# A change to a kernel

A Trainium2 kernel in raw Bass. Each change is traced through the code before it is run; then its result is given, and at the end why.

## The inputs

From the reference program:

~~~python
D_MODEL = 1024
BATCH = 1
SEQ = 512
DEPTH = 1
CTX_LEN = 256
GRID_W = 64
D_MIX = D_MODEL
D_CONV = D_MIX // 2
D_RWKV = D_MIX - D_CONV
RWKV_HEAD = 64
RWKV_HEADS = D_RWKV // RWKV_HEAD
W_LORA = 64
A_LORA = 64
G_LORA = 128
N_DIR = 2
D_FF = ((8 * D_MODEL // 3 + 127) // 128) * 128
PROJ = 3 * D_CONV + 3 * D_RWKV + W_LORA + A_LORA + G_LORA
RMS_EPS = 1e-6
GN_EPS = 64e-5
DECAY_SCALE = math.exp(-0.5)
MIX_WIDTH = D_MODEL
HG_HEADS = 4
HG_DK = 128
HG_DV = 128
HG_KEY_WIDTH = HG_HEADS * HG_DK
HG_VAL_WIDTH = HG_HEADS * HG_DV
HG_CHUNK = 64
ATT_HEADS = 8
ATT_KV_HEADS = 2
ATT_GROUP = ATT_HEADS // ATT_KV_HEADS
ATT_HD = 64
ATT_Q_WIDTH = ATT_HEADS * ATT_HD
ATT_KV_WIDTH = ATT_KV_HEADS * ATT_HD
WINDOW = 128
ATT_BLOCK = 128
HG_COLS = 2 * HG_KEY_WIDTH + 2 * HG_VAL_WIDTH
ATT_COLS = ATT_Q_WIDTH + 2 * ATT_KV_WIDTH
IN_COLS = HG_COLS + ATT_COLS
D_FF_2 = 2816
CONV_W = 3
EPS = 1e-6
_drawn_inputs = setup_inputs
def setup_inputs(seed=0):
    out = dict(first_inputs(seed))
    for name, value in second_inputs(seed + 1).items():
        if name != "x":
            out[name + "_2"] = value
    return out
def setup_inputs(seed=0):
    import zlib
    import numpy as np
    out = dict(_drawn_inputs(seed))
    spreads = {}
    factors = {'ctx': 3.706,
     'c_ctx': 8.0,
     'rw_w_up': 3.573,
     'rw_k_k': 8.0,
     'rw_k_a': 5.677,
     'rw_ln_g': 3.886,
     'rw_ln_b': 8.0,
     'ffn_conv_b': 8.0,
     'b_attn_2': 3.978,
     'hg_norm_w_2': 5.973,
     'sinks_2': 8.0,
     'norm_ffn_w_2': 3.902,
     'conv_b_2': 5.795,
     'final_norm_w_2': 2.865}
    for name, (base, spread) in spreads.items():
        noise = np.random.default_rng([zlib.crc32(name.encode()), seed]).standard_normal(out[name].shape)
        drawn = base * np.exp(spread * noise) if base else spread * noise
        out[name] = __import__('jax').numpy.asarray(drawn.astype(out[name].dtype))
    for name, factor in factors.items():
        out[name] = (out[name] * factor).astype(out[name].dtype)
    return out
~~~

## The kernel

This version passes the check below. Parts that the changes do not touch are left out, as marked.

~~~python
from contextlib import ExitStack
import numpy as np
import concourse.bass as bass
from concourse import mybir
F32 = mybir.dt.float32
F32R = mybir.dt.float32r
U32 = mybir.dt.uint32
ALU = mybir.AluOpType
ACT = mybir.ActivationFunctionType
AX = mybir.AxisListType
P = 128
D = 1024
KB = D // P
# ... lines 14 to 39 left out
for _name, _w in (("n1", KB), ("n2", KB), ("fin", KB), ("cs", 2 * KB), ("adab", 6 * KB), ("conva", 3 * 4),
                  ("wa0", 2 * 8), ("kk", 4), ("ka", 4), ("rk", 4), ("lng", 4), ("lnb", 4), ("fcw", FB * 10),
                  ("nmix", KB), ("nffn", KB), ("batt", 6), ("lb", 8), ("hgn", 1), ("sinks", NQ),
                  ("cw2", FB * 4), ("fin2", KB)):
# ... lines 44 to 79 left out
        before, upto = (t < s, t <= s) if d == 0 else (t > s, t >= s)
# ... lines 81 to 139 left out
def two_blocks(nc, xT, ctxT, vec, con, band, w8, w11, lora, gup, outT):
    with ExitStack() as ctx:
# ... lines 142 to 147 left out
        banks = [ctx.enter_context(nc.psum_tensor(f"bank{b}", [P, 512], F32)) for b in range(8)]
# ... lines 149 to 167 left out
        hf = overlay("hf", at_h, F32, KB, TX)
# ... lines 169 to 211 left out
        def vcol(name, *shape):
            o, w = VEC[name]
            a = v[:, o:o + w]
            if not shape:
                return a
            names = " ".join(f"d{i}" for i in range(len(shape)))
            return a.rearrange(f"p ({names}) -> p {names}", **{f"d{i}": n for i, n in enumerate(shape)})
# ... lines 219 to 350 left out
        sem("silu_c", "ada_row", "ada_turned", "mod", "squares", "square_sum", "mean_sq", "root", "root_mm", "sq_acc", "normed")
# ... lines 352 to 360 left out
        sem("pads_clean", "gate_in", "first_tap", "conv", "silu", "val_free")
# ... lines 362 to 417 left out
        bank = [banks[0:4], banks[4:8]]
# ... lines 419 to 429 left out
        def _(sp):
            def load(g, i, src, at, used):
                if used is not None:
                    sp.wait_ge(s[used[0]], used[1])
# ... lines 434 to 439 left out
                sp.dma_start(to, ap).then_inc(s[f"slot_in{g % 2}"], 16)
            def load_stage(name, src, at, begun=0):
# ... lines 442 to 445 left out
                if n > 3:
                    with sp.Fori(1, n // 2) as i:
# ... lines 448 to 457 left out
            def load_paced(g, at, m, u):
                sp.wait_ge(s["product"], DONE[g - 2])
                to = ring[:, g % 2, :].rearrange("p (c n) -> p c n", c=2)
                for e in range(PARTS):
                    step, l = pace(m, u, e)
                    sp.wait_ge(s[("nx_mm0", "dx_mm0")[l % 2]], 5 * step + l // 2 - 1)
                    c, half = e // 2, slice(KB * P // 2 * (e % 2), KB * P // 2 * (e % 2 + 1))
                    sp.dma_start(to[:, c, half], w8[2 * at + c][:, half]).then_inc(s[f"slot_in{g % 2}"], 16)
            sp.dma_start(v[:, :], vec).then_inc(s["vec_in"], 16)
            def load_ada(first, last):
                for g in range(first, last):
                    sp.dma_start(ada_w[g].rearrange("p e k m -> p e (k m)"),
                                 w8[0:2 * KB].rearrange("(e k) p n -> p e k n", e=2)[:, :, g]).then_inc(s[f"ada_in{g}"], 16)
            sp.dma_start(k_[:, 0:NFIRST], con[:, 0:NFIRST]).then_inc(s["con_in"], 16)
            sp.dma_start(x[:, :, :], xT).then_inc(s["x_in"], 16)
            load_ada(0, 1)
            load(FIRST, 0, w8, 8, None)
            load_ada(1, KB)
            sp.dma_start(ctx_sb, ctxT).then_inc(s["ctx_in"], 16)
            load_stage("W_IN", w8, 8, 1)
            sp.dma_start(k_[:, NFIRST:NCON], con[:, NFIRST:NCON]).then_inc(s["masks_in"], 16)
            sp.wait_ge(s["product"], DONE[SLOT["W_IN"] - 1])
            for k, r in enumerate(HALVES):
                for d in range(2):
                    sp.dma_start(up[d][r].rearrange("p j t -> p (j t)"),
                                 lora[r].rearrange("p (d k n) -> p d k n", d=2, k=2)[:, d, k]).then_inc(s["lora_in"], 16)
            load_stage("W_INB", w8, 16)
            load_stage("W_INC", w8, 17)
            g = SLOT["ADA2"]
            for u in range(2):
                load(g + u, 0, w8, 21 + u, FREED[g + u - 2])
            for m in range(8):
                for u in range(2):
                    g = PACED[2 * m + u]
                    load_paced(g, 21 + g - SLOT["ADA2"], m, u)
            sp.wait_ge(s["bh0"], 2 * NCC)
            sp.dma_start(gup_sb, gup).then_inc(s["lora_in"], 16)
            load_stage("W_OUT", w8, 37, 2)
            load_stage("UP1", w8, 41)
            load_stage("DOWN1", w11, 0)
            for n, slot in enumerate((2, 3, 0, 1, 4, 5, 10, 8, 9, 6, 7)):
                g = SLOT["W_IN2"] + n
                load(g, 0, w8, 63 + slot, FREED[g - 2])
                if n == 3:
                    sp.dma_start(band_sb, band[:, 1, :]).then_inc(s["masks_in"], 16)
                    sp.dma_start(k_[:, AT_LEVEL:AT_LEVEL + NLEVEL], con[:, NCON:]).then_inc(s["masks_in"], 16)
# ... lines 504 to 511 stand in the diff
        def _(pe):
            mm = nc.tensor.matmul
            def narrow(out, w, moving, **flags):
                for c in range(0, P, 32):
                    last = mm(out[c:c + 32], w[:, c:c + 32], moving, tile_position=(0, c), **flags)
                return last
            def ada_rows(w, out):
                for k in range(2):
                    for q in range(4):
                        last = mm(out[32 * q:32 * q + 32, :].rearrange("r (c m) -> r c m", c=2), siluc[:, 2 * q + k, :],
                                  w[:, :, 2 * q + k, :], start=k == 0, stop=k == 1, tile_position=(0, 32 * q))
                last.then_inc(s["product"], 1)
            def ada_sums(g):
                pe.wait_ge(s["ada_row"], g + 1)
                for e in range(2):
                    at = 2 * P * (g % 2) + P * e
                    last = narrow(banks[4 + g % 4][:, 2 * P + 2 * e:2 * P + 2 * e + 2], ada_row[:, g // 2, at:at + P], quarters,
                                  start=True, stop=True)
                last.then_inc(s["ada_turned"], 1)
            def sum_squares(sq, sums, count, first=0):
                for k in range(first, KB):
                    pe.wait_ge(s["squares"], count + k + 1)
                    last = blocks_summed(sums, sq[:, k, :], k == first, k == KB - 1 and not first)
                return last
            def blocks_summed(sums, src, first, last):
                for b, to in enumerate(sums):
                    ins = narrow(to, src[:, P * b:P * b + P], ones[:, 0:1], start=first, stop=last)
                return ins
            def sum_rest(acc, count):
                pe.wait_ge(s["sq_acc"], 1 + count)
                blocks_summed(sums_a, acc, True, False)
            def sum_last(sq, count):
                pe.wait_ge(s["squares"], count)
                blocks_summed(sums_a, sq, False, True).then_inc(s["square_sum"], 1)
            def root_spread(bank, at, blocks=4):
                for b in range(blocks):
                    last = nc.tensor.transpose(bank[:, P * b:P * b + P], st[:, at + b:at + b + 1].broadcast_to([P, P]), ident)
                last.then_inc(s["root_mm"], 1)
            def of_block(a, k):
                return a[k // 4][:, k % 4, :] if isinstance(a, list) else a[:, k, :]
            def split_product(out, w, n, hi, lo, k0, first, last, when=None, second=None):
                for k in range(n):
                    if when is not None:
# ... lines 555 to 561 left out
            def paired_block(outs, ws, hi, lo, normed, k, parted=True):
                pe.wait_ge(s["normed"], normed + k + 1)
# ... lines 564 to 571 left out
            def paired_product(outs, ws, hi, lo, normed):
                for k in range(KB):
                    paired_block(outs, ws, hi, lo, normed, k)
# ... lines 575 to 577 left out
            def stage(name, prods, taken, normed=None, before_last=None, base=0, begun=False, between=None, freed=None):
# ... lines 579 to 581 left out
                def body(i, u):
# ... lines 583 to 585 left out
                    if start and u == 0 and normed is not None:
# ... lines 587 to 589 left out
                        paired_product([banks[c][:, 0:t] for c, (_, _, t) in enumerate(prods)], w_of[name],
                                       *prods[0][1], normed)
# ... lines 592 to 626 left out
            def ffn_up(name, used, normed, beside=()):
                n0 = PIECE[name]
                def body(i, u):
                    if isinstance(i, int) and i == 0 and u == 0 and not beside:
                        pe.wait_ge(s["w_lo"], n0 + 2)
                        paired_product([banks[c][:, :] for c in range(2)], w_up, hf_hi, hf_lo, normed)
                        return
                    for c in range(2):
# ... lines 635 to 642 left out
                        split_product(banks[2 * u + c][:, :], w_up[c], KB, hf_hi, hf_lo, 0, True, True,
                                      ("normed", normed) if first else None, second)
# ... lines 645 to 674 left out
            pe.wait_ge(s["silu_c"], 1)
# ... lines 676 to 681 left out
            root_spread(banks[2], 0)
# ... lines 683 to 693 left out
            def context_root():
                pe.wait_ge(s["root"], 2)
                root_spread(banks[6], 4, TC // P)
            stage("W_IN", [(0, hx, TX), (1, hx, TX)], 0, begun=True, between=context_root)
            pe.wait_ge(s["normed"], 2 * KB)
# ... lines 699 to 1086 left out
            sum_last(hf[:, KB - 1, :], 3 * KB)
            unread(3, ycv[0], 2)
            pe.wait_ge(s["root"], 3)
            root_spread(banks[4], 0)
# ... lines 1091 to 1098 left out
            sum_last(hf[:, KB - 1, :], 5 * KB - 1)
# ... lines 1100 to 1106 left out
            root_spread(banks[4], 4)
            root_spread(banks[5], 0)
# ... lines 1109 to 1270 left out
            def out2_begun(first, last):
                for n in range(first, last):
# ... lines 1273 to 1275 left out
                    else:
                        pe.wait_ge(s["normed"], 6 * KB + n - 2 + 1)
# ... lines 1278 to 1292 left out
            pe.wait_ge(s["normed"], 6 * KB)
# ... lines 1294 to 1324 left out
            attended(1)
            in2(20)
            weights_turned(2)
            weights_turned(3)
            outputs(2)
            outputs(3)
            scores2(4)
            scores2(5)
            attended(2)
            output_sums()
            in2(21)
            weights_turned(4)
            attended(3)
            roots_spread(0)
            roots_spread(1)
            roots_spread(2)
            scores2(6)
            roots_spread(3)
            weights_turned(5)
            attended(4)
            scores2(7)
            attended(5)
            pe.wait_ge(s["w_lo"], PIECE["W_OUT2"] + 2)
            out2_begun(0, 2)
            weights_turned(6)
            out2_begun(2, 3)
            weights_turned(7)
            attended(6)
            out2_begun(3, 4)
            attended(7)
            out2_begun(4, KB)
            pe.wait_ge(s["a_o"], 8)
            stage("W_OUT2", [(c, (mx_hi, mx_lo), TX) for c in range(2)], 73, base=2, begun=True)
            def sums_up2():
                sum_rest(acc_out, 4)
                sum_last(sq_out2[:, KB - 1, :], 6 * KB)
            def root_up2():
                pe.wait_ge(s["root"], 5)
                root_spread(banks[4], 0)
            pe.wait_ge(s["taken"], 80)
            ffn_up("UP2", FB, 7 * KB - 2, (sums_up2, root_up2))
            ffn_down("DOWN2", 81, FB)
            sum_rest(acc_down[0], 5)
# ... lines 1368 to 1373 stand in the diff
            steps = Steps(se, "act_step")
            se.wait_ge(s["vec_in"], 16)
            se.wait_ge(s["silu_pad"], 1)
            act_f(siluc[:, :, 0:2], vcol("cs", KB, 2), ACT.Silu).then_inc(s["silu_c"], 1)
            def squares(src, to, after=None):
                for k in range(KB):
                    if after:
                        se.wait_ge(s[after[0]], after[1] + k + 1)
                    act_f(to[:, k, :], src[:, k, :], ACT.Square).then_inc(s["squares"], 1)
            roots = [0]
            def root(r):
                roots[0] += 1
                se.wait_ge(s["mean_sq"], roots[0])
                act_f(r, r, ACT.Sqrt).then_inc(s["root"], 1)
            def high(w, g, blocks, at, used, i, step):
                slot_ready(se, g, i)
                se.wait_ge(s["product"], used + step * i)
                act_f(w[:, 0], slot_view(g)[:, at:at + blocks, :], ACT.Copy).then_inc(s["w_hi"], 1)
            def split_up(name, i, u, c):
                p0 = DONE[SLOT[name] - 1]
                used = p0 if isinstance(i, int) and i == 0 and u == 0 else p0 + 2 * u - 2 + c + 1
                high(w_of[name][c], SLOT[name] + u, KB, c * KB, used, i, 4)
            def part_high(name):
                g = SLOT[name] + 1
                slot_ready(se, g, 0)
                se.wait_ge(s["pair_half"], PARTED[name] + 1)
                act_f(w_of[name][0][:, 0, HALF_K[0]], slot_view(g)[:, HALF_K[0], :], ACT.Copy).then_inc(s["w_part"], 1)
            def rest_high(name):
                g = SLOT[name] + 1
                se.wait_ge(s["product"], DONE[SLOT[name] - 1] + 1)
                act_f(w_of[name][0][:, 0, HALF_K[1]], slot_view(g)[:, HALF_K[1], :], ACT.Copy).then_inc(s["w_hi"], 1)
            def split_down(name, i, m, half):
                p0 = DONE[SLOT[name] - 1]
                start = isinstance(i, int) and i == 0 and m == 0
                g = SLOT[name] + 2 * m + half
                slot_ready(se, g, 2 * i)
                if not (start and half == 0):
                    se.wait_ge(s["product"], p0 if start else p0 + 2 * m + half - 1 + 4 * i)
                act_f(w_down[half][:, 0], slot_view(g, HALF), ACT.Copy).then_inc(s["w_hi"], 1)
            def split_first(name):
                for c in range(2):
                    split_up(name, 0, 0, c)
            split_n = [0]
            def squares_split(name, taken, to, gain=None, then=None, ahead=None):
                part_high(name)
                for j in range(4):
                    for c in range(2):
# ... lines 1421 to 1430 left out
                        if gain is not None:
                            act_f(hf_hi[:, m, :], x[:, m, :], ACT.Copy, scale=gain[:, m:m + 1]).then_inc(s["h_hi"], 1)
                        act_f(to[:, m, :], x[:, m, :], ACT.Square).then_inc(s["squares"], 1)
            split_n = [0]
            def split_input(to, src, ready, count):
                for k, (a, b) in enumerate(zip(to, src)):
                    se.wait_ge(s[ready], count + k + 1)
                    act_f(a, b, ACT.Copy).then_inc(s["h_hi"], 1)
            def split_normed(shift, to=hf_hi, src=hf):
                for k in range(KB):
                    se.wait_ge(s["h_f"], split_n[0] + k + 1)
                    bias = 0.0 if shift is None else shift[:, k:k + 1]
                    act_f(to[:, k, :], src[:, k, :], ACT.Copy if shift is None else ACT.Identity,
# ... lines 1444 to 1449 left out
            def modulation_row(g):
                se.wait_ge(s["product"], g + 1)
                at = 2 * P * (g % 2)
                act_f(ada_row[:, g // 2, at:at + 2 * P], banks[4 + g % 4][:, 0:2 * P],
                      ACT.Copy).then_inc(s["ada_row"], 1)
# ... lines 1455 to 1469 left out
            def take(to, bank, product, **kw):
                se.wait_ge(s["product"], product)
                act_f(to, bank, ACT.Copy, **kw).then_inc(s["taken"], 1)
# ... lines 1473 to 1505 left out
            def key_squares(j):
                act_f(kk_sq[:, j, :], kT[:, j, :], ACT.Square, scale=vcol("kk")[:, j:j + 1]).then_inc(s["head_sq"], 1)
# ... lines 1508 to 1521 left out
            gate_bias = vcol("wa0", 2, 2, NJ)
# ... lines 1523 to 1541 left out
            def update_in(n, d):
# ... lines 1543 to 1545 left out
                act_f(scans[d].gu, four(bank[d][3], 0, L), ACT.Copy, scale=-1.0).then_inc(s[f"gu{d}"], 1)
            def update_out(n, d):
# ... lines 1548 to 1551 left out
                for e, r in enumerate(HALVES):
                    act_f(values(d, n)[r, 1 - e], four(bank[d][3], NJ * L, L)[r], ACT.Copy).then_inc(s[f"gu{d}"], 1)
            def state_padded(n, d):
# ... lines 1555 to 1559 left out
                for e, r in enumerate(HALVES):
                    act_f(state_pad[d][r, e], scans[d].S[r, n % 2], ACT.Copy).then_inc(s[f"Sp{d}"], 1)
            def decay_exps(q):
                if q >= NC:
                    return
                for d, sc in enumerate(scans):
# ... lines 1566 to 1570 left out
                    act_f(sc.pe[:, :, at:at + L], sc.cum[q % 2], ACT.Exp, scale=-DECAY).then_inc(s[f"pe{d}"], 1)
                    act_f(sc.plast[:, q % 4, :], sc.cum[q % 2][:, :, end], ACT.Exp, scale=-DECAY).then_inc(s[f"pe{d}"], 1)
                for d, sc in enumerate(scans):
                    done("pe", d, 2 * q + 2)
                    act_f(sc.cum[q % 2], sc.cum[q % 2], ACT.Exp, scale=DECAY).then_inc(s[f"einv{d}"], 1)
            def tok_out(m, d):
# ... lines 1577 to 1580 left out
                act_f(scans[d].tok.rearrange("p j e t -> p (j e t)"), bank[d][1][:, :], ACT.Copy).then_inc(s[f"tok{d}"], 1)
            def first_result(n, d):
# ... lines 1583 to 1586 left out
                act_f(y_sum[:, :, at:at + L], four(bank[d][0], 0, L), ACT.Copy).then_inc(s[f"y_out{d}"], 1)
            def late_values(c):
# ... lines 1589 to 1591 left out
                act_f((v_c[:, c + 1] if c + 1 < NCC else v_x[:, c + 1 - NCC])[r, 1], turned[r, 1],
                      ACT.Copy).then_inc(s["val_out"], 1)
            def keys_in(q):
# ... lines 1595 to 1598 left out
                for d in range(2):
                    done("cum", d, q)
                    done("kd", d, q)
                    for j in range(NJ):
                        ins = act_f(keys_made(d, q)[:, j, :], gates[:, d, 1, place(d, q) // L, j, :], ACT.Identity,
                                    scale=vcol("ka")[:, j:j + 1], bias=unka[:, j:j + 1])
# ... lines 1605 to 1610 left out
            def ada_row_out(n):
# ... lines 1612 to 1614 left out
                act_f(ada_row2.rearrange("p m t -> p (m t)"), banks[0][:, :], ACT.Copy).then_inc(s["ada_row"], 1)
# ... lines 1616 to 1655 left out
            for n in range(NCC - 2, NC - 1):
# ... lines 1657 to 1660 left out
                if n == NC - 2:
# ... lines 1662 to 1664 left out
                    for j in range(4):
                        act_f(ycv[0][:, j, :], y_conv[:, j, :], ACT.Copy).then_inc(s["h_hi"], 1)
# ... lines 1667 to 1681 left out
            for j in range(NJ):
                se.wait_ge(s["gate_bonus"], j + 1)
                act_f(gate_gain[:, j, :], gate_banks[j][:, :], ACT.Copy,
                      scale=vcol("lng")[:, j:j + 1]).then_inc(s["gate_gain"], 1)
# ... lines 1686 to 1696 left out
            squares_split("W_OUT", 35, hf, ahead="UP1")
# ... lines 1698 to 1701 left out
            def ffn(first, up, down, taken, name):
# ... lines 1703 to 1706 left out
                def first_tap(i, u):
# ... lines 1708 to 1711 left out
                    act_f(conv[u].rearrange("p (y x) -> p y x", y=GRID_H), pad[u][:, 0:GRID_H, 0:GRID_W], ACT.Identity,
                          scale=tap_w[u][:, 0:1], bias=tap_w[u][:, 9:10]).then_inc(s["first_tap"], 1)
                def gate_in(i, u):
                    f0 = VEC["fcw"][0] + 10 * (2 * i + u)
                    act_f(tap_w[u], v[:, bass.ds(f0, 10)], ACT.Copy).then_inc(s["first_tap"], 1)
                    se.wait_ge(s["product"], p0 + 4 * i + 2 * u + 1)
                    act_f(pad[u][:, 1:1 + GRID_H, 1:1 + GRID_W],
                          banks[2 * u][:, :].rearrange("p (y x) -> p y x", y=GRID_H),
                          ACT.Copy).then_inc(s["gate_in"], 1)
                def body(i, u, last=False):
# ... lines 1722 to 1736 left out
                    if not (start and u == 0):
                        j = 2 * i + u - 1
                        act_f(act_high(j), silu[1 - u], ACT.Copy).then_inc(s["act_hi"], 1)
# ... lines 1740 to 1748 left out
                    if last:
                        act_f(act_high(FB - 1), silu[u], ACT.Copy).then_inc(s["act_hi"], 1)
                se.wait_ge(s["pads_clean"], 2 * name)
# ... lines 1752 to 1758 left out
                def tile(i, m, last=False):
# ... lines 1760 to 1766 left out
                    act_f(hf[:, mt, :], x[:, mt, :], ACT.Square).then_inc(s["squares"], 1)
                    if name == 1:
                        act_f(hf_b[:, mt, :], x[:, mt, :], ACT.Square,
                              scale=vcol("fin")[:, mt]).then_inc(s["squares"], 1)
# ... lines 1771 to 1785 left out
            def taken2(t):
# ... lines 1787 to 1790 left out
                bank, bias = banks[t % 2][:, :], vcol("batt")
# ... lines 1792 to 1794 left out
                elif t < 8:
                    ins = act_f(qh[:, t - 4, :], bank, ACT.Copy, scale=HC ** -0.5)
                elif t < 12:
                    ins = act_f(vv[:, t - 8, :], bank, ACT.Copy)
# ... lines 1799 to 1802 left out
                else:
                    ins = act_f(g2[:, t - 18, :], bank, ACT.Copy)
# ... lines 1805 to 1808 left out
            def values_out(hd):
                se.wait_ge(s["h_v_mm"], hd + 1)
                act_f(v_tok2[:, hd, :], banks[4 + hd][:, :], ACT.Copy).then_inc(s["h_v"], 1)
            def keys_out(hd):
                se.wait_ge(s["h_k_mm"], hd + 1)
                act_f(k_tok2[:, hd, :], banks[2 + hd % 2][:, :], ACT.Copy).then_inc(s["h_k"], 1)
            def outputs_out(hd):
                se.wait_ge(s["h_o_mm"], hd + 1)
                act_f(sqg[:, hd, :], banks[2 + hd % 2][:, :], ACT.Square).then_inc(s["head_sq"], 1)
                act_f(og[:, hd, :], banks[2 + hd % 2][:, :], ACT.Copy).then_inc(s["h_o"], 1)
# ... lines 1819 to 1825 left out
            def weights_out(u):
# ... lines 1827 to 1830 left out
                for g in range(2):
                    bank = banks[4 + 2 * (u % 2) + g][:, :]
                    src = bank.rearrange("p (a c t) -> p a c t", a=2, c=2)
                    if first:
                        ins = act_f(pT[u % 2][:, g, :, 1, :], src[:, :, 1, :], ACT.Copy)
                    else:
                        ins = act_f(pT[u % 2][:, g].rearrange("p a c t -> p (a c t)"), bank, ACT.Copy)
                    ins.then_inc(s["a_t"], 1)
            def attended_out(u):
                i, jj = u % NB, u // NB
                se.wait_ge(s["a_o_mm"], u + 1)
                act_f(aq[:, 2 * jj:2 * jj + 2, HC * i:HC * i + HC],
                      banks[u % 2][:, 0:2 * HC].rearrange("p (a t) -> p a t", a=2), ACT.Copy).then_inc(s["a_o"], 1)
            def out_piece_high(c):
# ... lines 1845 to 1847 left out
                act_f(w_out2[c][:, 0], slot_view(g)[:, c * KB:c * KB + KB, :], ACT.Copy).then_inc(s["w_hi"], 1)
            def mixed_high(k, src, ready, count):
                se.wait_ge(s[ready], count)
                act_f(mx_hi[:, k, :], src, ACT.Copy).then_inc(s["h_hi"], 1)
# ... lines 1852 to 1883 left out
            for p in range(0, P, HD):
                act_f(rows[p:p + LOW, :, p + LOW:p + HD], blocks16(banks[2][p:p + LOW, :], LOW),
                      ACT.Copy).then_inc(s["h_t"], 1)
            se.wait_ge(s["h_s"], 6)
            for p in range(0, P, LOW):
                act_f(rows[p:p + LOW, :, p:p + LOW], blocks16(diag[p:p + LOW, :], LOW), ACT.Copy).then_inc(s["h_t"], 1)
# ... lines 1890 to 1892 left out
            act_f(vat.rearrange("p n t -> p (n t)"), banks[4][:, :], ACT.Copy).then_inc(s["a_v"], 1)
            se.wait_ge(s["h_mm"], 8)
            for c in range(2):
                act_f(rows[0:HD, 8 * c:8 * c + 8, HD:HC], blocks16(banks[2 + c][0:HD, :], HD),
                      ACT.Copy).then_inc(s["h_t"], 1)
# ... lines 1898 to 1908 left out
            weights_out(1)
            attended_out(0)
            softmax(2)
            taken2(19)
            outputs_out(0)
            outputs_out(1)
            attended_out(1)
            softmax(3)
            taken2(20)
            weights_out(2)
            weights_out(3)
            outputs_out(2)
            outputs_out(3)
            out_piece_high(0)
            attended_out(2)
            softmax(4)
            out_piece_high(1)
            softmax(5)
            se.wait_ge(s["head_rec"], 3)
            act_f(st2, st2, ACT.Sqrt).then_inc(s["head_root"], 1)
            taken2(21)
            weights_out(4)
            attended_out(3)
            for hd in range(NH):
                act_f(g2[:, hd, :], g2[:, hd, :], ACT.Silu).then_inc(s["g_silu"], 1)
            weights_out(5)
            for k in (4, 5):
                mixed_high(k, aq[:, k - 4, :], "a_o", 4)
            softmax(6)
            mixed_high(0, og[:, 0, :], "mix2", 1)
            softmax(7)
            attended_out(4)
            attended_out(5)
            weights_out(6)
            mixed_high(1, og[:, 1, :], "mix2", 2)
            weights_out(7)
            attended_out(6)
            mixed_high(2, og[:, 2, :], "mix2", 3)
            mixed_high(3, og[:, 3, :], "mix2", 6)
            attended_out(7)
            for k in (6, 7):
                mixed_high(k, aq[:, k - 4, :], "a_o", 8)
            squares_split("W_OUT2", 73, sq_out2, vcol("nffn"), "UP2")
            split_up("UP2", 0, 1, 0)
# ... lines 1953 to 1958 stand in the diff
            pool.wait_ge(s["ctx_in"], 16)
            pool.wait_ge(s["mean_sq"], 1)
            for k in range(KB):
                nc.gpsimd.tensor_tensor(hc[:, k, :], ctx_sb[:, k, :], ctx_sb[:, k, :], ALU.mult).then_inc(s["squares"], 1)
            pool.wait_ge(s["con_in"], 16)
            pool.wait_ge(s["masks_in"], 16)
            pool.wait_ge(s["product"], DONE[SLOT["ADA2"] - 1])
            for d, sc in enumerate(scans):
                nc.gpsimd.memset(sc.S, 0.0).then_inc(s["presets"], 1)
                nc.gpsimd.memset(sc.w6, 0.0).then_inc(s["presets"], 1)
                nc.gpsimd.memset(sc.pe[:, :, (L if d else 0):(L if d else 0) + 1], 1.0).then_inc(s["presets"], 1)
                nc.gpsimd.tensor_tensor(sc.Y1, ident[:, 0:L].unsqueeze(1).broadcast_to([P, NJ, L]),
                                        ident[:, L:P].unsqueeze(1).broadcast_to([P, NJ, L]),
                                        ALU.add).then_inc(s["presets"], 1)
            def done(name, d, count):
                if count > 0:
                    pool.wait_ge(s[f"{name}{d}"], count)
            steps = Steps(pool, "pool_step")
            def times(to, a, b, name, d):
                nc.gpsimd.tensor_tensor(to, a, b, ALU.mult).then_inc(s[f"{name}{d}"], 1)
            def erase_keys(q, d):
                at, a = place(d, q), gates[:, d, 1, place(d, q) // L]
                done("kd", d, q + 1)
                steps.do(nc.gpsimd.tensor_tensor(a, a, kk[:, :, at:at + L], ALU.mult))
            def write_keys(q, d):
                at = place(d, q)
                done("kd", d, q + 1)
                steps.do(nc.gpsimd.tensor_tensor(keys_made(d, q), keys_made(d, q), kT[:, :, at:at + L], ALU.mult))
            def undecayed(q):
                if q == NCC:
                    pool.wait_ge(s["gate"], 4 + 4 * NJ)
                for d in range(2):
                    erase_keys(q, d)
                    write_keys(q, d)
            def rows_decayed(q, d):
                sc, at = scans[d], place(d, q)
                done("pe", d, 2 * q + 1)
                done("gu_mm", d, 2 * (q - 3) + 1)
                times(sc.ktrt[:, q % 3, :, 0:L], kk[:, :, at:at + L], sc.pe[:, :, d:d + L], "kt", d)
            def results_decayed(q, d):
                sc, at = scans[d], place(d, q) - TC
                done("y_mm", d, q - 3 - NCC + 1)
                times(sc.ktrt[:, q % 3, :, L:2 * L], rT[:, :, at:at + L], sc.pe[:, :, 1 - d:1 - d + L], "rt", d)
            def erase_decayed(q, d, e):
# ... lines 2003 to 2047 left out
            pool.wait_ge(s["mixed"], NJ)
            for a in pad:
                nc.gpsimd.memset(a, 0.0).then_inc(s["pads_clean"], 1)
            def accumulate(pairs, base):
                n = len(pairs)
                for k in range(1, KB - 1):
                    pool.wait_ge(s["squares"], base + n * (k + 1))
                    for e, (acc, sq) in enumerate(pairs):
                        if k > 1:
                            steps.last(n - 1 if k < KB - 2 else n - 1 - e)
                        ins = nc.gpsimd.tensor_tensor(acc, sq[:, 0, :] if k == 1 else acc, sq[:, k, :], ALU.add)
                        if k < KB - 2:
                            steps.do(ins)
                        else:
                            ins.then_inc(s["sq_acc"], 1)
            accumulate([(acc_out, hf)], 2 * KB)
            def act_low(first):
                with nc.gpsimd.Fori(0, FB // 2) as i:
                    for u in range(2):
                        j = 2 * i + u
                        pool.wait_ge(s["act_hi"], first + 1 + j)
                        nc.gpsimd.tensor_tensor(act_lo[:, bass.ds(j, 1), :].rearrange("p a t -> p (a t)"), silu[u], act_hi[:, bass.ds(j, 1), :].rearrange("p a t -> p (a t)"),
                            ALU.subtract).then_inc(s["act_lo"], 1)
            act_low(0)
            accumulate([(acc_down[0], hf), (acc_down[1], hf_b)], 3 * KB)
            pool.wait_ge(s["taken"], 51)
            steps.do(nc.gpsimd.memset(hreset, 1.0))
            steps.last()
            nc.gpsimd.memset(blocks16(hreset)[:, :, 0:1], 0.0).then_inc(s["pads2"], 1)
            nc.gpsimd.memset(sT, 0.0).then_inc(s["pads2"], 1)
            def gated(hd):
                pool.wait_ge(s["g_silu"], hd + 1)
                pool.wait_ge(s["h_n"], hd + 1)
                nc.gpsimd.tensor_tensor(og[:, hd, :], og[:, hd, :], g2[:, hd, :], ALU.mult).then_inc(s["mix2"], 1)
            for hd in range(NH - 1):
                gated(hd)
            for n, k in enumerate(MIXED[0:2]):
                pool.wait_ge(s["h_hi"], MIX_HIGH + n + 1)
                nc.gpsimd.tensor_tensor(mx_lo[1][:, k - 4, :], aq[:, k - 4, :], mx_hi[:, k, :],
                                        ALU.subtract).then_inc(s["mix2"], 1)
            gated(NH - 1)
            accumulate([(acc_out, sq_out2)], 5 * KB)
            pool.wait_ge(s["taken"], 81)
            for a in pad1:
# ... lines 2092 to 2097 stand in the diff
            steps = Steps(dve, "dve_step")
            norms = [0]
            def token_means(to, sums, inc=None):
                norms[0] += 1
                dve.wait_ge(s["square_sum"], norms[0])
                for b, a in enumerate(sums):
                    steps.do(V.tensor_scalar(st[:, to + b:to + b + 1], a, 1.0 / D, EPS, ALU.mult, ALU.add))
                steps.last()
            def token_roots():
                token_means(0, sums_a)
                V.reciprocal(st[:, 0:4], st[:, 0:4]).then_inc(s["mean_sq"], 1)
            def token_roots_twice():
                token_means(0, sums_a)
                steps.do(V.reciprocal(st[:, 0:4], st[:, 0:4]))
                steps.last()
                norms[0] += 1
                dve.wait_ge(s["square_sum"], norms[0])
                for b, a in enumerate(sums_b):
                    steps.do(V.scalar_tensor_tensor(st[:, 4 + b:5 + b], a, 1.0 / D, st[:, b:b + 1], ALU.mult, ALU.mult))
                steps.last()
                steps.do(V.tensor_scalar(st[:, 4:8], st[:, 4:8], EPS, None, ALU.add))
                steps.last()
                steps.do(V.reciprocal(st[:, 4:8], st[:, 4:8]))
                steps.last()
                V.tensor_tensor(st[:, 4:8], st[:, 4:8], st[:, 0:4], ALU.mult).then_inc(s["mean_sq"], 1)
            def norm(to, src, r, gain):
                for k in range(KB):
                    V.scalar_tensor_tensor(to[:, k, :], src[:, k, :], gain[:, k:k + 1], r, ALU.mult,
                                           ALU.mult).then_inc(s["normed"], 1)
            split_n = [0]
            split_n = [0]
            def low_input(low, whole, high):
                split_n[0] += 1
                dve.wait_ge(s["h_hi"], split_n[0])
                V.tensor_tensor(low, whole, high, ALU.subtract).then_inc(s["normed"], 1)
            def norm_split(gain, shift=None, to=hf, src=x, r=rstd[:, :], parts=(hf_hi, hf_lo)):
                for k in range(KB + 1):
                    if k < KB:
                        V.scalar_tensor_tensor(to[:, k, :], src[:, k, :], gain[:, k:k + 1], r, ALU.mult,
                                               ALU.mult).then_inc(s["h_f"], 1)
                    if k > 0:
                        high, low, whole = parts[0][:, k - 1, :], parts[1][:, k - 1, :], to[:, k - 1, :]
                        if shift is None:
                            low_input(low, whole, high)
                        else:
                            split_n[0] += 1
                            dve.wait_ge(s["h_hi"], split_n[0])
                            V.scalar_tensor_tensor(low, whole, shift[:, k - 1:k], high, ALU.add,
                                                   ALU.subtract).then_inc(s["normed"], 1)
            def root_spread(n):
                dve.wait_ge(s["root_mm"], n)
# ... lines 2149 to 2177 left out
            def modulation(k):
                dve.wait_ge(s["ada_turned"], k + 1)
                V.tensor_tensor(mod1[:, :, k, :], banks[4 + k % 4][:, 2 * P:2 * P + 4].rearrange("p (e c) -> p e c", e=2),
                                spread(vcol("adab", 6, KB)[:, 0:2, k], 2, 2), ALU.add).then_inc(s["mod"], 1)
                dve.wait_ge(s["mod"], k + 1)
                steps.do(V.scalar_tensor_tensor(gains[:, 0:2, k], mod1[:, 1, k, :], 1.0,
                                                vcol("n1")[:, k:k + 1].broadcast_to([P, 2]), ALU.add, ALU.mult))
# ... lines 2185 to 2188 left out
            def block_low(k, parts, whole, c):
                split_n[0] += 1
                dve.wait_ge(s["h_hi"], split_n[0])
                V.scalar_tensor_tensor(parts[1][:, k, :], whole[:, k, :], mod1[:, 0, k, c:c + 1], parts[0][:, k, :], ALU.add,
                                       ALU.subtract).then_inc(s["normed"], 1)
            for k in range(KB):
                modulation(k)
                if k == 0:
                    root_spread(1)
# ... lines 2198 to 2217 left out
            root_spread(2)
# ... lines 2219 to 2229 left out
            cw = vcol("conva", 3, 4)
# ... lines 2231 to 2251 left out
            for j in range(NJ):
                V.scalar_tensor_tensor(rkr[:, j, :], rT[:, j, :], vcol("rk")[:, j:j + 1], kT[:, j, TC:TT], ALU.mult,
# ... lines 2254 to 2262 left out
            for j in range(NJ):
                dve.wait_ge(s["pre_mm"], j + 1)
                V.scalar_tensor_tensor(kk[:, j, TC:TT], kT[:, j, TC:TT], vcol("kk")[:, j:j + 1], banks[6 - 2 * (j % 2)][:, :],
                                       ALU.mult, ALU.mult)
                V.scalar_tensor_tensor(kk[:, j, 0:TC], kT[:, j, 0:TC], vcol("kk")[:, j:j + 1], banks[7 - 2 * (j % 2)][:, 0:TC],
# ... lines 2268 to 2361 left out
            def mod_out(n):
# ... lines 2363 to 2366 left out
                V.tensor_tensor(mod[:, at:at + 4, :], banks[4][:, 0:8].rearrange("p (m c) -> p m c", c=2),
                                spread(vcol("adab")[:, at:at + 4], 4, 2), ALU.add).then_inc(s["mod"], 1)
# ... lines 2369 to 2379 left out
            def keys_in(q, d):
                done("cum", d, q)
                for j in range(NJ):
                    ins = V.tensor_scalar(keys_made(d, q)[:, j, :], gates[:, d, 1, place(d, q) // L, j, :],
                                          vcol("ka")[:, j:j + 1], unka[:, j:j + 1], ALU.mult, ALU.add)
# ... lines 2385 to 2395 left out
            steps.do(V.tensor_scalar(unka, vcol("ka"), -1.0, 1.0, ALU.mult, ALU.add))
# ... lines 2397 to 2517 left out
            for j in range(NJ):
                dve.wait_ge(s["gate_mm"], j + 1)
                V.scalar_tensor_tensor(bonus[:, j, :], bonus[:, j, :], vcol("lnb")[:, j:j + 1], gate_banks[j][:, :],
# ... lines 2521 to 2558 left out
            def residual(name, gate=None, low=None, then=None, base=0):
                p0 = DONE[SLOT[name] - 1]
                def low_part(m):
                    split_n[0] += 1
                    dve.wait_ge(s["h_hi"], split_n[0])
                    V.scalar_tensor_tensor(hf_lo[:, m, :], x[:, m, :], low[:, m:m + 1], hf_hi[:, m, :], ALU.mult,
                                           ALU.subtract).then_inc(s["normed"], 1)
# ... lines 2566 to 2582 left out
            steps.do(V.scalar_tensor_tensor(gain2[:, :], mod[:, 4 * KB:5 * KB, 0], 1.0, vcol("n2"), ALU.add,
# ... lines 2584 to 2588 left out
            root_spread(3)
            norm_split(gain2, mod[:, 3 * KB:4 * KB, 0], r=banks[4][:, :])
            def ffn(first, up, down, taps, per, gate=None, scale=None):
                p0 = DONE[SLOT[up] - 1]
                def body(i, u, last=False):
# ... lines 2594 to 2605 left out
                    if scale is not None:
                        dve.wait_ge(s["product"], p0 + 4 * i + 2 * u + 1)
                        V.tensor_tensor(pad1[u][:, 2:2 + TX], banks[2 * u][:, :], scale, ALU.mult).then_inc(s["gate_in"], 1)
# ... lines 2609 to 2623 left out
                    if scale is not None:
                        steps.do(V.tensor_tensor(silu[u], silu[u], scale, ALU.mult))
# ... lines 2626 to 2675 left out
            steps.do(V.tensor_tensor(gain2[:, :], vcol("fin"), vcol("nmix"), ALU.mult))
# ... lines 2677 to 2679 left out
            root_spread(4)
            norm_split(gain2, to=h_2, r=banks[4][:, :], parts=h2)
            part_low("W_IN2")
            lb = vcol("lb", 2, 4)
# ... lines 2684 to 2714 left out
            def scale(l):
# ... lines 2716 to 2743 left out
            sink_order = vcol("sinks", 4, 2).rearrange("p j g -> p g j")
# ... lines 2745 to 2775 left out
            def rooted_out(hd):
                dve.wait_ge(s["h_r_mm"], hd + 1)
                V.scalar_tensor_tensor(og[:, hd, :], og[:, hd, :], vcol("hgn"), root_banks[hd][:, :], ALU.mult,
# ... lines 2779 to 2783 left out
            root_spread(5)
            norm(x, x, banks[5][:, :], vcol("fin"))
# ... lines 2786 to 2801 left out
            scale(1)
            scale(2)
# ... lines 2804 to 2807 left out
            scale(3)
            low2(11)
            for l in range(2, 5):
                pick(l)
                decay(l + 2)
                scale(l + 2)
# ... lines 2814 to 2816 left out
            scale(7)
# ... lines 2818 to 2830 left out
            low2(18)
            masked(1)
            normalised(0)
            states(0, 2)
            low2(19)
            normalised(1)
            states(2, 3)
            low2(20)
            masked(2)
            low2(21)
            masked(3)
            normalised(2)
            normalised(3)
            masked(4)
            masked(5)
            dve.wait_ge(s["head_sum"], 3)
            steps.do(V.tensor_scalar(st2, banks[2][:, 0:NHB], 1.0 / HC, EPS, ALU.mult, ALU.add))
            steps.last()
            V.reciprocal(st2, st2).then_inc(s["head_rec"], 1)
            normalised(4)
            for c in range(2):
                low_up("W_OUT2", 0, 0, c)
            normalised(5)
            rooted_out(0)
            rooted_out(1)
            rooted_out(2)
            masked(6)
            rooted_out(3)
            masked(7)
            normalised(6)
            assert split_n[0] == MIX_HIGH
            split_n[0] += 2
            mixed_low(0)
            normalised(7)
            for k in MIXED[3:]:
                mixed_low(k)
            residual("W_OUT2", low=vcol("nffn"), then="UP2", base=2)
            token_roots()
            low_up("UP2", 0, 1, 0)
            root_spread(6)
            steps.do(V.tensor_copy(rr, banks[4][:, :]))
            steps.last()
            dve.wait_ge(s["pads_clean"], 4)
# ... lines 2874 to 2880 stand in the diff
    return t.reshape(m // P, P, k)
def _halves(w):
    t = _tiles(w).reshape(D // P, P, 2, HALF * P)
    return t.transpose(0, 2, 1, 3).reshape(2 * D // P, P, HALF * P)
def _columns(v):
    return v.reshape(-1, P).T
def _arrange(a):
    g = {n: np.asarray(v) for n, v in a.items()}
    dc = D // 2
    w_in = g["w_in"][0]
    w_in = np.concatenate([w_in[:, :4 * dc], w_in[:, 6 * dc + 128:], w_in[:, 4 * dc:6 * dc + 128]], axis=1)
    up1 = g["ffn_w_up"][0].reshape(D, 2, FB, P).transpose(0, 2, 1, 3).reshape(D, 2 * DFF)
    up2 = np.stack([g["w_gate_2"][0].reshape(D, FB, P), g["w_up_2"][0].reshape(D, FB, P)], axis=2).reshape(D, 2 * DFF)
    head = np.concatenate([np.arange(64) + 64 * h for j in range(4) for h in (j, j + 4)])
    w_in2 = g["w_in_2"][0]
    w_in2 = np.concatenate([w_in2[:, :2048], w_in2[:, 2048 + head], w_in2[:, 2560:]], axis=1)
    w_out2 = g["w_out_2"][0]
    w_out2 = np.concatenate([w_out2[:512], w_out2[512 + head]], axis=0)
    batt = g["b_attn_2"][0]
    batt = np.concatenate([batt[head], batt[512:]])
    ada = _tiles(g["ada_w"][0])
    w8 = np.concatenate([ada[:16], _tiles(w_in), ada[16:], _tiles(g["w_out"][0]), _tiles(up1),
                         _tiles(w_in2), _tiles(w_out2), _tiles(up2)])
    w11 = np.concatenate([_halves(g["ffn_w_down"][0]), _halves(g["w_down_2"][0])])
    lora = np.zeros((P, 2, 2, 4, P), np.float32)
    for d in range(2):
        lora[:64, d, 0] = g["rw_w_up"][0, d].reshape(64, 4, P)
        lora[64:, d, 1] = g["rw_a_up"][0, d].reshape(64, 4, P)
    vec = np.zeros((P, NVEC), np.float32)
    def put(name, v):
        o, w = VEC[name]
        vec[:, o:o + w] = v.reshape(P, w)
    put("n1", _columns(g["norm1_g"]))
    put("n2", _columns(g["norm2_g"]))
    put("fin", _columns(g["final_g"]))
    put("cs", np.stack([_columns(g["c"]), _columns(g["c_ctx"])], axis=2))
    put("adab", _columns(g["ada_b"]))
    put("conva", _columns(g["conv_a_w"]))
    put("wa0", np.concatenate([_columns(g[n][0, d]) for d in range(2) for n in ("rw_w0", "rw_a0")], axis=1))
    put("kk", _columns(g["rw_k_k"]))
    put("ka", _columns(g["rw_k_a"]))
    put("rk", _columns(g["rw_r_k"]))
    put("lng", _columns(g["rw_ln_g"]))
# ... lines 2924 to 2935 left out
    put("fin2", _columns(g["final_norm_w_2"]))
# ... lines 2937 to 2955 left out
~~~

## The check

Each version is built for the chip and then run in the instruction-level simulator with its race detector on. The run must end, and the outputs must be finite and agree with the reference within bounds. A version can fail by a data race, a semaphore race, a deadlock, NaN or inf, wrong values, a read of memory that it has not written, or a refusal by the build. The simulator fills memory that was never written with NaN and refuses most reads of bytes that still belong to an earlier tile. The race detector takes semaphore waits and drains, with what follows from them, as order. Queue order serves between TensorE's matmuls and transposes, except in the row-tile case below; on another engine it does not order a compute instruction's write after an earlier compute instruction's read, whatever the distance. It also counts as data races, when nothing orders them, two engines on one PSUM bank and 32-partition quadrant, reads included; two matmuls from different row tiles of one tiling mode into one bank and quadrant; and two Pool instructions in which different Q7 cores both read or both write the same 16 partitions, the cores being counted from each operand's start partition. A wait on an engine's compute instruction covers its earlier compute instructions. Most reads of SBUF or PSUM bytes last written under another tensor's name are refused, padding included.

## Change 1, to the kernel above

~~~diff
--- before.py
+++ after.py
@@ -504,8 +504,11 @@
             load_stage("W_OUT2", w8, 74)
             load_stage("UP2", w8, 78)
             load_stage("DOWN2", w11, 16)
-            for k in range(0, KB, 2):
-                sp.wait_ge(s["normed"], 8 * KB + k)
+            for k in (2, 4, 0, 6):
+                if k:
+                    sp.wait_ge(s["normed"], 8 * KB + k - 2)
+                else:
+                    sp.wait_ge(s["pads_clean"], 6)
                 sp.dma_start(outT[:, k:k + 2], x[:, k:k + 2, :]).then_inc(s["out"], 16)
             sp.wait_ge(s["out"], 16 * KB // 2)
         @block.tensor
@@ -1368,6 +1371,7 @@
             sum_last(hf[:, KB - 1, :], 7 * KB)
             pe.wait_ge(s["root"], 6)
             root_spread(banks[4], 0)
+            root_spread(banks[5], 0)
         @block.scalar
         def _(se):
             act_f = nc.scalar.activation
@@ -1953,6 +1957,10 @@
             root(st[:, 0:4])
             ffn(FB, "UP2", "DOWN2", 81, 2)
             root(st[:, 0:4])
+            for k in range(2):
+                act_f(x[:, k, :], x[:, k, :], ACT.Copy, scale=vcol("fin2")[:, k:k + 1]).then_inc(s["silu_c"], 1)
+            se.wait_ge(s["root_mm"], 8)
+            act_f(hf[:, 0, :], banks[5][:, :], ACT.Copy).then_inc(s["silu_c"], 1)
         @block.gpsimd
         def _(pool):
             nc.gpsimd.memset(siluc[:, :, :], 0.0).then_inc(s["silu_pad"], 1)
@@ -2092,6 +2100,9 @@
                 nc.gpsimd.memset(a[:, 0:2], 0.0).then_inc(s["pads_clean"], 1)
             act_low(FB)
             accumulate([(acc_down[0], hf)], 6 * KB)
+            pool.wait_ge(s["silu_c"], 4)
+            for k in range(2):
+                nc.gpsimd.tensor_tensor(x[:, k, :], x[:, k, :], hf[:, 0, :], ALU.mult).then_inc(s["pads_clean"], 1)
         @block.vector
         def _(dve):
             V = nc.vector
@@ -2874,7 +2885,9 @@
             ffn(FB, "UP2", "DOWN2", taps_causal, 3, scale=rr)
             token_roots()
             root_spread(7)
-            norm(x, x, banks[4][:, :], vcol("fin2"))
+            for k in range(2, KB):
+                V.scalar_tensor_tensor(x[:, k, :], x[:, k, :], vcol("fin2")[:, k:k + 1], banks[4][:, :], ALU.mult,
+                                       ALU.mult).then_inc(s["normed"], 1)
 def _tiles(w, blocks=KB):
     k, m = w.shape
     t = w.reshape(k // P, P, m // P, P).transpose(2, 1, 0, 3)
~~~

### Trace

1. The hunks in order.
- SP: the four output DMAs go in the order k = 2, 4, 0, 6. Blocks 2 to 7 wait on `normed`, blocks 0 and 1 on `pads_clean` >= 6.
- TensorE: a second `root_spread(banks[5], 0)` reads `st[:, 0:4]` and writes all 512 columns of bank 5, with one more `root_mm`.
- ScalarE: two in-place copies of `x[:, 0]` and `x[:, 1]` scaled by `fin2`, then bank 5 copied to `hf[:, 0, :]`. That is three more `silu_c`.
- Pool: a wait on `silu_c` 4, then two in-place products of `x[:, k]` with `hf[:, 0, :]`, and two more `pads_clean`.
- VectorE: the last norm covers k = 2 to 7 only, so six `normed` in place of eight.

2. `normed` by numbers. `ffn_up("UP2", FB, 7 * KB - 2, ...)` puts the count before UP2's eight inputs at 54, hence 62 before the final norm. The old wait for k = 0 was 64, two instructions on, which agrees. VectorE now reaches 63 after block 2, 64 after block 3, 66 after block 5 and 68 after block 7. SP waits `8 * KB + k - 2`: 64 for k = 2, 66 for k = 4, 68 for k = 6. Each is exactly the second block of its pair. No printed wait asks for 69 or 70 any more.

3. Does `pads_clean` 6 mean both Pool products? The loop over `pad` gives 2, the loop over `pad1` gives 4, matching the waits `2 * name` with name = 2 and `dve.wait_ge(s["pads_clean"], 4)`. The new products give 5 and 6. All come from Pool, so 6 is met only by the second product. The DMA of `x[:, 0:2, :]` then reads finished bytes. The final wait is 16 * 8 // 2 = 64, four DMAs of 16, unchanged.

4. `silu_c`. The opening Silu gives 1, and TensorE waits for 1 only. The new instructions give 2, 3 and 4; the last is the copy to `hf[:, 0, :]`. Any further increment would have to be in lines left out; none is printed. Pool's wait of 4 therefore covers that copy and both scaled blocks.

5. `root_mm`. TensorE's spreads are bank 2 (1), context bank 6 (2), bank 4 (3), banks 4 and 5 after DOWN1 (4 and 5), `root_up2` (6), bank 4 at the end (7), bank 5 (8). VectorE uses 1 to 7 in step. ScalarE's wait for 8 is met only by the new spread. No cycle forms: TensorE needs `root` 6, which ScalarE raises in `root(st[:, 0:4])` before it waits for 8.

6. Can bank 5 still have a reader when the new transposes write it? The DOWN2 bank assignment and the place of `sums_a` are left out. Whatever they are, TensorE first passes `pe.wait_ge(s["root"], 6)`. That increment is ScalarE's, after all its earlier PSUM reads, and it follows `mean_sq` 6, the VectorE reciprocal after the residual reads and after the sums were read. All earlier readers on both engines are finished. After it, VectorE reads bank 4 only and ScalarE reads bank 5 only after `root_mm` 8. While VectorE reads bank 4, TensorE writes bank 5, and the Trainium skill's PSUM page makes the collision one of bank and quadrant, so different banks are clean. The transposes use the full array like those on bank 4, and earlier writes to the bank are in TensorE's own order; those whose results were consumed are complete in any case.

7. ScalarE writes `x[:, 0]` in place. Who touched it before? The residual on VectorE wrote it, ordered by `mean_sq` 6, awaited in `root`. ScalarE itself read it in the tile's `act_f(hf[:, mt, :], x[:, mt, :], ACT.Square)`; queue order would not order this write after that read. The chain is: TensorE waits `squares` 7 * KB in `sum_last`, raises `square_sum`, VectorE waits for it in `token_means`, raises `mean_sq`, ScalarE waits for that. The last square is inside that count, so all eight reads are ended. No instruction of the final VectorE norm names blocks 0 or 1 any longer.

8. ScalarE writes `hf[:, 0, :]`. Pool read the old square there at k = 1 of `accumulate([(acc_down[0], hf)], 6 * KB)`. TensorE's `sum_rest(acc_down[0], 5)` waits `sq_acc` 6. The printed accumulates give 1 + 2 + 1 + 1 = 5, one short of 6, so one increment stands in lines left out; were it absent the unchanged kernel would hang, and the last Pool add is therefore needed for 6 if that extra one is earlier. In that case Pool's read precedes `square_sum`, hence `root_mm` 8. The extra increment's position cannot be printed, but the wait's own use of `acc_down[0]` requires the last add to be covered. TensorE reads only `hf[:, KB - 1, :]` directly.

9. Names and overlays. `hf` is an overlay of F32, KB by TX. The new write and the Pool read both use the name `hf`, and the whole 512-column block is written before it is read. The squares of DOWN2 already used this block, so no live tensor of DOWN2 shares it; after DOWN2 nothing printed reads the area.

10. Pool accesses. `x[:, k, :]` has been written by ScalarE under the name `x`, and `silu_c` 4 covers it. Both operands are in SBUF, so the ban on PSUM for Pool is kept. All operands start at partition 0, so each Q7 core stays on its own 16 partitions and the two products share no written bytes. Pool had no earlier read of `x` in printed lines.

11. Legality. `ACT.Copy` with a `[P, 1]` scale stands elsewhere, as in `scale=vcol("lng")[:, j:j + 1]`, and ScalarE may read PSUM. `vcol("fin2")` has KB columns, so slices 0:1 and 1:2 are inside. The direct VectorE operation has one PSUM input, `banks[4][:, :]`, plus a pointer scalar.

12. Values. A transpose of the broadcast column places the root of token j in column j on every partition, so bank 5 equals bank 4. Blocks 0 and 1 become (x * gain) * r in fp32, the same association as the VectorE form. The blocks are in final residual state, since `token_roots` is after DOWN2. DMA indices for out and x agree for each k.

13. Weighing. Counts, banks and values close. The riskiest new access is the in-place write of `x[:, 0]` by ScalarE after its own Square read, closed by `se.wait_ge(s["mean_sq"], roots[0])` through `squares` and `square_sum`; next is the overwrite of `hf[:, 0, :]`, closed through `sq_acc` and `root_mm` 8. What remains open is an unseen use of `silu_c`. The forecast is a pass.

Verdict before the run: it passes the check (chance of passing: 90 in 100).

### Result

The version passed the check.

## Why change 1 passed

A near version failed with a data race:

~~~text
PsumBankConflict: PSUM bank conflict (core 0): Activation READ(bank4) and the earlier DVE READ(bank4) both use PSUM bank 4, partitions 0-31, and nothing orders them: the earlier instruction is DVE instruction #1497 and engine Activation is only synchronized with DVE instructions through #1491.
[cut]
~~~

From that version to this one:

~~~diff
--- before.py
+++ after.py
@@ -1372,4 +1372,5 @@
             pe.wait_ge(s["root"], 6)
             root_spread(banks[4], 0)
+            root_spread(banks[5], 0)
         @block.scalar
         def _(se):
@@ -1959,6 +1960,6 @@
             for k in range(2):
                 act_f(x[:, k, :], x[:, k, :], ACT.Copy, scale=vcol("fin2")[:, k:k + 1]).then_inc(s["silu_c"], 1)
-            se.wait_ge(s["root_mm"], 7)
-            act_f(hf[:, 0, :], banks[4][:, :], ACT.Copy).then_inc(s["silu_c"], 1)
+            se.wait_ge(s["root_mm"], 8)
+            act_f(hf[:, 0, :], banks[5][:, :], ACT.Copy).then_inc(s["silu_c"], 1)
         @block.gpsimd
         def _(pool):
~~~

The version could most easily have broken at the PSUM bank that ScalarE reads for the spread root. VectorE's last loop reads `banks[4][:, :]` for blocks 2 to 7, and after `root_mm` 7 nothing orders ScalarE against that loop.

In the near version ScalarE waited for `root_mm` 7 and copied `banks[4][:, :]` into `hf[:, 0, :]`. The message names that pair: Activation READ(bank4) against DVE READ(bank4), with Activation synchronized with DVE only through #1491 while the earlier read is #1497. Two reads suffice, because the check counts two engines on one bank and 32-partition quadrant as a race. The Trainium skill's PSUM page reports `PSUM_COLLISION` for ScalarE and VectorE reads too.

Here `root_spread(banks[5], 0)` makes a second copy of the same roots. `se.wait_ge(s["root_mm"], 8)` orders ScalarE's read of bank 5 after it, and the printed VectorE loop stays on bank 4. TensorE writes bank 5 only after `pe.wait_ge(s["root"], 6)`, which follows the earlier PSUM reads of both engines.

The SBUF handovers also hold: `mean_sq` 6 precedes ScalarE's writes of `x`, `silu_c` 4 precedes Pool's products, and `pads_clean` 6 precedes the DMA.

On a chip. No chip run of this version is shown, and a pass in the simulator leaves that open.

The trace in hindsight. The forecast was right. Step 6 decided it: different banks for VectorE and ScalarE, with bank 5 free after `root` 6; step 5 supplied the count of 8 for `root_mm`. Step 13 ranked the in-place write of `x[:, 0]` as riskiest, whereas the near run broke at the bank. Step 8 rested on an increment in left-out lines: the printed `sq_acc` total is 5 against a wait for 6. The printed `sum_rest(acc_out, 4)` waits for 5 with only 4 printed adds before it, so the missing one comes earlier and 6 includes the last add. The pass settles, for the simulator, the doubts about unseen uses of `silu_c` and earlier users of bank 5.

To carry over. When a second engine takes over part of a loop whose operand sits in PSUM, check whether both engines now read the same bank and quadrant unordered. If a second copy is made in another bank, check the semaphore count that covers it and that the bank's earlier readers have finished.
